# A change to a kernel

A Trainium2 kernel in Tile. Each change is traced through the code before it is run; then its result is given, and at the end why.

## The inputs

From the reference program:

~~~python
D_MODEL = 1024
BATCH = 1
SEQ = 256
DEPTH = 2
HEAD_DIM = 64
CONV_CH = 256
CONV_WIDTH = 31
NSA_HEADS = 8
NSA_KV_HEADS = 2
NSA_GROUP = NSA_HEADS // NSA_KV_HEADS
NSA_DIM = NSA_HEADS * HEAD_DIM
NSA_KV_DIM = NSA_KV_HEADS * HEAD_DIM
CMP_BLOCK = 32
CMP_STRIDE = 16
SEL_BLOCK = 64
SEL_TOP = 16
WIN = 512
FORCE_SCORE = 1e4
DIL_PAIRS = ((128, 1), (512, 4), (2048, 16))
DIL_HEADS = 4
DIL_GROUP_DIM = DIL_HEADS * HEAD_DIM
D_FF = 2816
FFN_CONV_WIDTH = 3
ROPE_THETA = 10000.0
NORM_EPS = 1e-6
Q_BLOCK = 128
ATTN_SCALE = HEAD_DIM ** -0.5
NEG_INF = -1e30
MIX_DIM = CONV_CH + NSA_DIM + DIL_GROUP_DIM
IN_WIDTHS = (CONV_CH, CONV_CH, NSA_DIM, NSA_KV_DIM, NSA_KV_DIM, NSA_KV_DIM, NSA_KV_DIM, NSA_KV_DIM, NSA_KV_DIM, 3 * NSA_HEADS, 3 * DIL_GROUP_DIM, 3 * DIL_GROUP_DIM, 3 * DIL_GROUP_DIM)
IN_DIM = 2 * CONV_CH + NSA_DIM + 6 * NSA_KV_DIM + 3 * NSA_HEADS + 9 * DIL_GROUP_DIM
kernel_name = "hymba_conv_nsa_dilated_hybrid"
~~~

The reference program's inputs, by name, type and shape:

~~~text
x: float32 [1, 256, 1024]
positions: int32 [1, 256]
attn_norm: float32 [2, 1024]
w_in: float32 [2, 1024, 4120]
conv_dw: float32 [2, 31, 256]
conv_dw_b: float32 [2, 256]
conv_ln_g: float32 [2, 256]
conv_ln_b: float32 [2, 256]
conv_pw: float32 [2, 256, 256]
conv_pw_b: float32 [2, 256]
nsa_q_norm: float32 [2, 64]
nsa_k_norm: float32 [2, 64]
cmp_k_pos: float32 [2, 32, 64]
cmp_k_w1: float32 [2, 2048, 64]
cmp_k_w2: float32 [2, 64, 64]
cmp_v_pos: float32 [2, 32, 64]
cmp_v_w1: float32 [2, 2048, 64]
cmp_v_w2: float32 [2, 64, 64]
dil_q_norm: float32 [2, 64]
dil_k_norm: float32 [2, 64]
w_out: float32 [2, 1024, 1024]
ffn_norm: float32 [2, 1024]
w_up: float32 [2, 1024, 5632]
ffn_dw: float32 [2, 3, 5632]
ffn_dw_b: float32 [2, 5632]
w_down: float32 [2, 2816, 1024]
~~~

## The kernel

This version passes the check below.

~~~python
from contextlib import ExitStack
import numpy as np
import concourse.bacc as _bacc
import concourse.bass as bass
import concourse.tile as tile
from concourse import mybir
from concourse._compat import with_exitstack
from concourse.bass_utils import run_bass_kernel_spmd
from concourse.masks import make_identity
F32 = mybir.dt.float32
F32R = mybir.dt.float32r
I32 = mybir.dt.int32
AF = mybir.ActivationFunctionType
ALU = mybir.AluOpType
AX = mybir.AxisListType
P = 128
D = 1024
KT = D // P
S = 256
NT = S // P
L = 2
FF = 2816
NF = FF // P
EPS = 1e-6
BIG = 1e30
TAPS = 31
MAGIC = float(0x5F3759DF)
ROUND = 12582912.0
TWO_PI = 6.283185307179586
PI_CLAMP = 3.1415925
IN_CHUNKS = []
IN_CHUNKS.append(("a", list(range(1280, 1792))))
IN_CHUNKS.append(("a0", list(range(1024, 1280)) + list(range(1792, 1816))))
IN_CHUNKS.append(("b", list(range(512, 1024))))
for _b in range(2):
    IN_CHUNKS.append((f"c{_b}", list(range(_b * P, _b * P + P)) + list(range(256 + _b * P, 256 + _b * P + P))))
for _j in range(2):
    for _n, _o in (("q", 1816), ("k", 2584), ("v", 3352)):
        IN_CHUNKS.append((f"d{_n}{_j}", [_o + g * 256 + _j * P + i for g in range(3) for i in range(P)]))
OUT_ORDER = (2, 3, 4, 5, 6, 0, 1, 7)
PIECE = 1024
def piece_list():
    out = []
    for l in range(L):
        for name, cols in IN_CHUNKS:
            nk = 4 if len(cols) == 256 else 2
            for h in range(KT // nk):
                out.append((l, name, h, nk * len(cols)))
            if name == "a0":
                out += [(l, "w1", 0, PIECE), (l, "w1", 1, PIECE)]
        for i in range(KT):
            out.append((l, "out", i, PIECE))
        for f in range(NF):
            out += [(l, "up", 2 * f, PIECE), (l, "up", 2 * f + 1, PIECE)]
        for i in range(NF):
            out.append((l, "down", i, PIECE))
    return out
PIECES = piece_list()
OFFSETS = np.concatenate([[0], np.cumsum([P * n for *_, n in PIECES])]).tolist()
NPF = 2 * TAPS + 8 + 32 + 512 + 128
NFF = NF * 8
def _rows(w, k0, nk):
    return w[k0 * P:(k0 + nk) * P].reshape(nk, P, -1).transpose(1, 0, 2)
def lay_stream(w_in, w1k, w1v, w_out, w_up, w_down):
    flat = np.empty((OFFSETS[-1],), np.float32)
    chunks = dict(IN_CHUNKS)
    for i, (l, name, h, n) in enumerate(PIECES):
        dst = flat[OFFSETS[i]:OFFSETS[i + 1]].reshape(P, n)
        if name == "w1":
            dst.reshape(P, 16, 64)[...] = (w1k, w1v)[h][l].reshape(16, P, 64).transpose(1, 0, 2)
        elif name == "out":
            dst[...] = _rows(w_out[l], OUT_ORDER[h], 1)[:, 0]
        elif name == "up":
            f, k = divmod(h, 2)
            v = dst.reshape(P, 4, 2, P)
            v[:, :, 0] = _rows(w_up[l][:, f * P:(f + 1) * P], 4 * k, 4)
            v[:, :, 1] = _rows(w_up[l][:, FF + f * P:FF + (f + 1) * P], 4 * k, 4)
        elif name == "down":
            dst[...] = _rows(w_down[l], h, 1)[:, 0]
        else:
            cols = chunks[name]
            nk = n // len(cols)
            dst.reshape(P, nk, len(cols))[...] = _rows(w_in[l][:, cols], h * nk, nk)
    return flat
def lay_features(i):
    out = np.zeros((L, P, NFF + NPF), np.float32)
    for l in range(L):
        c = 0
        def put(a):
            nonlocal c
            a = a.reshape(a.shape[0], -1)
            out[l, :a.shape[0], c:c + a.shape[1]] = a
            c += a.shape[1]
        taps = i["ffn_dw"][l].reshape(3, 2, NF, P)
        bias = i["ffn_dw_b"][l].reshape(1, 2, NF, P)
        put(np.concatenate([taps, bias]).transpose(3, 2, 1, 0))
        put(i["conv_dw"][l].reshape(TAPS, 2, P).transpose(2, 1, 0))
        for n in ("conv_dw_b", "conv_ln_g", "conv_ln_b", "conv_pw_b"):
            put(i[n][l].reshape(2, P).T)
        for n in ("cmp_k_pos", "cmp_v_pos"):
            put(i[n][l].reshape(16, P).T)
        put(_rows(i["conv_pw"][l], 0, 2))
        put(np.concatenate([i["cmp_k_w2"][l], i["cmp_v_w2"][l]], axis=1))
    return out
def constants():
    il = np.arange(P)[:, None]
    jl = np.arange(P)[None, :]
    causal = np.where(jl <= il, 0.0, BIG)
    zero = np.zeros((P, P))
    parts = [zero, causal, zero]
    for g, (w, r) in enumerate(((128, 1), (512, 4), (2048, 16))):
        far = P + il - jl
        parts.append(np.where((far <= w) & (far % r == 0), 0.0, BIG))
        near = il - jl
        parts.append(np.where((near >= 0) & (near % r == 0), 0.0, BIG))
    end = 16 * np.arange(16)[None, :] + 31
    seen = [end <= t * P + il for t in range(NT)]
    parts += [np.where(s, 0.0, BIG) for s in seen]
    parts += [s.astype(np.float64) for s in seen]
    head = (np.arange(P)[:, None] // 16 == np.arange(4)[None, :]).astype(np.float64)
    parts.append(head)
    half = 32
    freq = np.power(np.float32(10000.0), -np.arange(half, dtype=np.float32) / np.float32(half)).astype(np.float32)
    parts.append(np.broadcast_to(freq[None, :], (P, half)))
    return np.concatenate([np.asarray(p, np.float32) for p in parts], axis=1)
RAW_BUFS = 4
W_BUFS = 6
AHEAD = 4
CONST_N = 9 * P + 4 * 16 + 4
def inv_two_pi_parts():
    from fractions import Fraction
    digits = Fraction(15915494309189533576888376337251436203445964574046, 10 ** 50)
    out = []
    for j in range(1, 5):
        scale = Fraction(2) ** (12 * j + 2)
        q = int(digits * scale)
        p = Fraction(q, 1) / scale
        out.append(float(p))
        digits -= p
    return out
@with_exitstack
def tile_hybrid_trunk(ctx, tc, x_in, pos_in, stream, feats, gains, norms, const_in, out):
    nc = tc.nc
    cp = ctx.enter_context(tc.tile_pool(name="cp", bufs=1))
    wp = ctx.enter_context(tc.tile_pool(name="wp", bufs=3))
    sp = ctx.enter_context(tc.tile_pool(name="sp", bufs=2))
    ps = ctx.enter_context(tc.tile_pool(name="ps", bufs=1, space=bass.MemoryType.PSUM))
    def mm_bank(nm):
        return ps.tile([P, 512], F32, tag="mm", name=nm, bufs=3)
    def tp_bank(nm):
        return ps.tile([P, 512], F32, tag="tp", name=nm, bufs=2)
    def sc_bank(nm):
        return ps.tile([P, 1024], F32, tag="sc", name=nm, bufs=1)
    def o_bank(nm):
        return ps.tile([P, 512], F32, tag="o", name=nm, bufs=1)
    def copy_act(o, i, **kw):
        nc.scalar.activation(out=o, in_=i, func=AF.Copy, **kw)
    def tt(o, a, b, op):
        nc.vector.tensor_tensor(out=o, in0=a, in1=b, op=op)
    def ts(o, a, s1, s2, op0, op1=None, eng=None):
        e = eng or nc.vector
        if op1 is None:
            e.tensor_scalar(out=o, in0=a, scalar1=s1, scalar2=None, op0=op0)
        else:
            e.tensor_scalar(out=o, in0=a, scalar1=s1, scalar2=s2, op0=op0, op1=op1)
    def stt(o, a, s, b, op0, op1):
        nc.vector.scalar_tensor_tensor(out=o, in0=a, scalar=s, in1=b, op0=op0, op1=op1)
    x_sb = [cp.tile([P, D], F32, name=f"x{t}") for t in range(NT)]
    def load_x(t):
        for h in range(2):
            nc.sync.dma_start(x_sb[t][:, h * 512:(h + 1) * 512], x_in[0, t * P:(t + 1) * P, h * 512:(h + 1) * 512])
    pos_i = cp.tile([P, 3], I32, name="pos_i")
    nc.vector.memset(pos_i, 0)
    for t in range(NT):
        nc.sync.dma_start(pos_i[:, t:t + 1], pos_in[0, t * P:(t + 1) * P].rearrange("(p o) -> p o", o=1))
    for g in range(2):
        nc.sync.dma_start(
            pos_i[g * 16:g * 16 + 15, 2:3],
            pos_in[0, 31:S:16].rearrange("(c s) -> c s", s=1),
        )
    freq = cp.tile([P, 32], F32, name="freq")
    nc.sync.dma_start(freq, const_in[:, CONST_N:CONST_N + 32])
    load_x(0)
    gain_tiles = {}
    def load_gain(i):
        g = sp.tile([P, D], F32, tag="gain", name=f"gain{i}", bufs=1)
        nc.sync.dma_start(g, norms[i:i + 1, :].broadcast_to([P, D]))
        gain_tiles[i] = g
    ident = cp.tile([P, P], F32, name="ident")
    make_identity(nc, ident)
    load_gain(0)
    load_x(1)
    emitted = {}
    state = {"next": 0}
    def emit_piece():
        i = state["next"]
        l, name, h, n = PIECES[i]
        raw = wp.tile([P, PIECE], F32, tag="raw", name=f"raw{i}", bufs=RAW_BUFS)
        nc.sync.dma_start(raw[:, :n], stream[OFFSETS[i]:OFFSETS[i] + P * n].rearrange("(p n) -> p n", p=P))
        if name == "w1":
            emitted[i] = raw
        else:
            hi = wp.tile([P, PIECE], F32R, tag="whi", name=f"whi{i}", bufs=W_BUFS)
            lo = wp.tile([P, PIECE], F32R, tag="wlo", name=f"wlo{i}", bufs=W_BUFS)
            step = 512 if i < 4 else PIECE
            for a in range(0, n, step):
                b = min(n, a + step)
                copy_act(hi[:, a:b], raw[:, a:b])
                tt(lo[:, a:b], raw[:, a:b], hi[:, a:b].bitcast(F32), ALU.subtract)
            emitted[i] = (hi, lo)
        state["next"] += 1
    cursor = {"i": 0}
    def take(name):
        i = cursor["i"]
        assert PIECES[i][1] == name, (PIECES[i], name)
        while state["next"] < min(len(PIECES), i + 1 + AHEAD):
            emit_piece()
        cursor["i"] += 1
        return emitted.pop(i)
    def rsqrt_into(y, a, shape, nm):
        h = sp.tile(shape, F32, tag="nwh", name=f"nwh{nm}", bufs=2)
        t = sp.tile(shape, F32, tag="nwt", name=f"nwt{nm}", bufs=2)
        ts(y.bitcast(I32), a.bitcast(I32), -0.5, MAGIC, ALU.mult, ALU.add)
        ts(h, a, -0.5, None, ALU.mult)
        one = shape[1] == 1
        for _ in range(3):
            if one:
                ts(t, y, y, h, ALU.mult, ALU.mult)
                ts(y, t, 1.5, y, ALU.add, ALU.mult)
            else:
                tt(t, y, y, ALU.mult)
                tt(t, t, h, ALU.mult)
                stt(y, t, 1.5, y, ALU.add, ALU.mult)
    xT_hi = cp.tile([P, KT, S], F32R, name="xT_hi")
    xT_lo = cp.tile([P, KT, S], F32R, name="xT_lo")
    def norm_tile(t, gi, nm):
        x = x_sb[t]
        g = gain_tiles[gi]
        ss = sp.tile([P, 2], F32, tag="ss", name=f"ss{nm}", bufs=2)
        xn = sp.tile([P, D], F32, tag="xn", name=f"xn{nm}", bufs=1)
        for h in range(2):
            sl = slice(h * 512, h * 512 + 512)
            nc.scalar.activation(out=xn[:, sl], in_=x[:, sl], func=AF.Square, accum_out=ss[:, h:h + 1])
        a = sp.tile([P, 1], F32, tag="na", name=f"na{nm}", bufs=2)
        ts(a, ss[:, 0:1], ss[:, 1:2], 1.0 / D, ALU.add, ALU.mult)
        ts(a, a, EPS, None, ALU.add)
        r = sp.tile([P, 1], F32, tag="nr", name=f"nr{nm}", bufs=2)
        rsqrt_into(r, a, [P, 1], nm)
        for h in range(2):
            sl = slice(h * 512, h * 512 + 512)
            stt(xn[:, sl], x[:, sl], r, g[:, sl], ALU.mult, ALU.mult)
            tp = tp_bank(f"tpx{nm}{h}")
            for k in range(4):
                nc.tensor.transpose(tp[:, k * P:(k + 1) * P], xn[:, h * 512 + k * P:h * 512 + (k + 1) * P], ident)
            tv = tp.rearrange("p (k c) -> p k c", k=4)
            hi = xT_hi[:, h * 4:h * 4 + 4, t * P:(t + 1) * P]
            lo = xT_lo[:, h * 4:h * 4 + 4, t * P:(t + 1) * P]
            copy_act(hi, tv)
            tt(lo, tv, hi.bitcast(F32), ALU.subtract)
    cos_t = cp.tile([P, 3, 32], F32, name="cos_t")
    sin_t = cp.tile([P, 3, 32], F32, name="sin_t")
    with tc.tile_pool(name="trig", bufs=1) as tr:
        pos_f = tr.tile([P, 3], F32, name="pos_f")
        nc.vector.tensor_copy(pos_f, pos_i)
        ang = tr.tile([P, 3, 32], F32, name="ang")
        tt(ang, pos_f.unsqueeze(2).broadcast_to([P, 3, 32]), freq.unsqueeze(1).broadcast_to([P, 3, 32]), ALU.mult)
        sp2 = tr.tile([P, 2, 96], F32, name="sp2")
        ang2 = ang.rearrange("p a b -> p (a b)")
        ts(sp2[:, 0, :].bitcast(I32), ang2.bitcast(I32), -4096, None, ALU.bitwise_and)
        tt(sp2[:, 1, :], ang2, sp2[:, 0, :], ALU.subtract)
        parts = inv_two_pi_parts()
        xx = tr.tile([P, 2, len(parts), 96], F32, name="xx")
        rr = tr.tile([P, 2, len(parts), 96], F32, name="rr")
        for j, p in enumerate(parts):
            ts(xx[:, :, j, :], sp2, p, None, ALU.mult)
        for _ in range(2):
            ts(rr, xx, ROUND, -ROUND, ALU.add, ALU.add)
            tt(xx, xx, rr, ALU.subtract)
        tn = tr.tile([P, 96], F32, name="tn")
        rn = tr.tile([P, 96], F32, name="rn")
        nc.vector.tensor_reduce(out=tn, in_=xx.rearrange("p h j n -> p n (h j)"), op=ALU.add, axis=AX.X)
        ts(rn, tn, ROUND, -ROUND, ALU.add, ALU.add)
        tt(tn, tn, rn, ALU.subtract)
        ts(tn, tn, TWO_PI, PI_CLAMP, ALU.mult, ALU.min)
        ts(tn, tn, -PI_CLAMP, None, ALU.max)
        nc.scalar.activation(out=sin_t.rearrange("p a b -> p (a b)"), in_=tn, func=AF.Sin)
        ts(rn, tn, -1.0, None, ALU.mult)
        tt(rn, rn, tn, ALU.min)
        ts(rn, rn, TWO_PI / 4, None, ALU.add)
        nc.scalar.activation(out=cos_t.rearrange("p a b -> p (a b)"), in_=rn, func=AF.Sin)
    norm_tile(0, 0, "a00")
    emit_piece()
    norm_tile(1, 0, "a01")
    emit_piece()
    cst = cp.tile([P, CONST_N], F32, name="cst")
    nc.sync.dma_start(cst, const_in[:, 0:CONST_N])
    edge = cst[:, 0:384]
    dilm = cst[:, 384:1152]
    cmadd = cst[:, 1152:1184].rearrange("p (t c) -> p t c", t=2)
    cm01 = cst[:, 1184:1216].rearrange("p (t c) -> p t c", t=2)
    ind = cst[:, 1216:1220]
    feat = []
    grow = []
    for l in range(L):
        f = cp.tile([P, NFF], F32, name=f"ffeat{l}")
        nc.sync.dma_start(f, feats[l, :, 0:NFF])
        feat.append(f)
        g = cp.tile([P, 4, 64], F32, name=f"grow{l}")
        nc.sync.dma_start(g.rearrange("p a b -> p (a b)"), gains[l:l + 1, :].broadcast_to([P, 256]))
        grow.append(g)
    ones_m = cp.tile([P, P], F32, name="ones_m")
    nc.vector.memset(ones_m, 1.0 / 256.0)
    ones_1 = cp.tile([P, P], F32, name="ones_1")
    nc.vector.memset(ones_1, 1.0)
    a_pad = cp.tile([P, 2, S + TAPS - 1], F32, name="a_pad")
    nc.vector.memset(a_pad, 0.0)
    def dense3(o, a_hi, a_lo, b_hi, b_lo, start, stop):
        nc.tensor.matmul(o, a_hi, b_hi, start=start, stop=False)
        nc.tensor.matmul(o, a_hi, b_lo, start=False, stop=False)
        nc.tensor.matmul(o, a_lo, b_hi, start=False, stop=stop)
    def split_cols(w, nk):
        return [x[:, :].rearrange("p (k c) -> p k c", k=nk) for x in w]
    def tok_chunk(name, n, split, nm):
        banks = [mm_bank(f"{nm}_{t}") for t in range(NT)]
        def run(t, w, part):
            hi, lo = (x[:, :2 * n].rearrange("p (k c) -> p k c", k=2) for x in w)
            for k in range(2):
                kk = part * 2 + k
                dense3(banks[t][:, :n], xT_hi[:, kk, t * P:(t + 1) * P], xT_lo[:, kk, t * P:(t + 1) * P],
                       hi[:, k, :], lo[:, k, :], kk == 0, kk == KT - 1)
        if split:
            w = [take(name) for _ in range(4)]
            for t in range(NT):
                for part in range(4):
                    run(t, w[part], part)
        else:
            for part in range(4):
                w = take(name)
                for t in range(NT):
                    run(t, w, part)
        return banks
    def feat_block(ws, bank):
        parts = [split_cols(w, 4) for w in ws]
        for h in range(2):
            for k in range(KT):
                hi, lo = parts[k // 4]
                sl = slice(h * P, (h + 1) * P)
                dense3(bank[:, h * S:(h + 1) * S], hi[:, k % 4, sl], lo[:, k % 4, sl], xT_hi[:, k, :], xT_lo[:, k, :], k == 0, k == KT - 1)
    for l in range(L):
        f = sp.tile([P, NPF], F32, tag="feat", name=f"feat{l}", bufs=1)
        nc.gpsimd.dma_start(f, feats[l, :, NFF:])
        ffp = feat[l].rearrange("p (f h k) -> p f h k", f=NF, h=2)
        c0 = 0
        def field(n):
            nonlocal c0
            v = f[:, c0:c0 + n]
            c0 += n
            return v
        dw = field(2 * TAPS).rearrange("p (b k) -> p b k", b=2)
        dwb, lng, lnb, pwb = (field(2) for _ in range(4))
        pe = field(32).rearrange("p (a i) -> p a i", a=2)
        pw = field(512).rearrange("p (k m) -> p k m", k=2)
        w2 = field(128)[0:64].rearrange("p (a e) -> p a e", a=2)
        mctx = ExitStack()
        mp = mctx.enter_context(tc.tile_pool(name=f"mix{l}", bufs=1))
        gs = mp.tile([P, 4, 64], F32, name="gs")
        gc = mp.tile([P, 4, 64], F32, name="gc")
        for q in range(4):
            s = -0.125 if q in (0, 2) else 1.0
            ts(gc[:, q, :], grow[l][:, q, :], s, 1.0, ALU.mult, ALU.mult, eng=nc.gpsimd)
            ts(gs[:, q, 0:32], grow[l][:, q, 32:64], -s, 1.0, ALU.mult, ALU.mult, eng=nc.gpsimd)
            ts(gs[:, q, 32:64], grow[l][:, q, 0:32], s, 1.0, ALU.mult, ALU.mult, eng=nc.gpsimd)
        ctab = []
        stab = []
        for q in range(4):
            ns = 3 if q == 1 else 2
            c = mp.tile([P, ns, 2, 32], F32, name=f"ctab{q}")
            s = mp.tile([P, ns, 2, 32], F32, name=f"stab{q}")
            for dst, tr_, gg in ((c, cos_t, gc), (s, sin_t, gs)):
                nc.gpsimd.tensor_tensor(
                    out=dst,
                    in0=tr_[:, 0:ns, :].unsqueeze(2).broadcast_to([P, ns, 2, 32]),
                    in1=gg[:, q, :].rearrange("p (a b) -> p a b", a=2).unsqueeze(1).broadcast_to([P, ns, 2, 32]),
                    op=ALU.mult,
                )
            ctab.append(c)
            stab.append(s)
        def rope(srcs, H, q, slots, nm, dup=False, np_=P):
            n = len(srcs)
            def small(tag):
                return mp.tile([P, n * H], F32, tag=tag, name=f"{tag}{nm}", bufs=2)[:np_]
            a, r, h_, t_ = (small(x) for x in ("ra", "rr", "rh", "rt"))
            z1s = []
            for i in range(n):
                v = srcs[i].rearrange("p (h d) -> p h d", h=H)
                z1 = mp.tile([P, H * 64], F32, tag="zr", name=f"z1{nm}{i}", bufs=3)[:np_].rearrange("p (h d) -> p h d", h=H)
                z2 = mp.tile([P, H, 64], F32, tag="z2", name=f"z2{nm}{i}", bufs=1)[:np_]
                sq = mp.tile([P, 64], F32, tag="sq", name=f"sq{nm}{i}", bufs=2)[:np_]
                for h in range(H):
                    nc.scalar.activation(out=sq, in_=v[:, h], func=AF.Square, accum_out=a[:, i * H + h:i * H + h + 1])
                cb = ctab[q][:np_, slots[i]].rearrange("p a b -> p (a b)").unsqueeze(1).broadcast_to([np_, H, 64])
                tt(z1, v, cb, ALU.mult)
                sb = stab[q][:np_, slots[i]].unsqueeze(1).broadcast_to([np_, H, 2, 32])
                tt(z2.rearrange("p h (a b) -> p h a b", a=2), v.rearrange("p h (a b) -> p h a b", a=2)[:, :, ::-1, :], sb, ALU.mult)
                tt(z1, z1, z2, ALU.add)
                z1s.append(z1)
            ts(a, a, 1.0 / 64.0, EPS, ALU.mult, ALU.add)
            ts(r.bitcast(I32), a.bitcast(I32), -0.5, MAGIC, ALU.mult, ALU.add)
            ts(h_, a, -0.5, None, ALU.mult)
            for _ in range(3):
                tt(t_, r, r, ALU.mult)
                tt(t_, t_, h_, ALU.mult)
                stt(r, t_, 1.5, r, ALU.add, ALU.mult)
            outs = []
            for i in range(n):
                rv = r[:, i * H:(i + 1) * H].unsqueeze(2)
                if dup:
                    d = mp.tile([P, H * 2 * 64], F32, tag="zr", name=f"zd{nm}{i}", bufs=3)[:np_]
                    tt(d.rearrange("p (h u d) -> p h u d", h=H, u=2), z1s[i].unsqueeze(2).broadcast_to([np_, H, 2, 64]),
                       rv.unsqueeze(3).broadcast_to([np_, H, 2, 64]), ALU.mult)
                    outs.append(d)
                else:
                    tt(z1s[i], z1s[i], rv.broadcast_to([np_, H, 64]), ALU.mult)
                    outs.append(z1s[i].rearrange("p h d -> p (h d)"))
            return outs
        load_gain(2 * l + 1)
        yT_hi = mp.tile([P, KT, S], F32R, name="yT_hi")
        yT_lo = mp.tile([P, KT, S], F32R, name="yT_lo")
        KG = [mp.tile([P, 528], F32, name=f"KG{g}") for g in range(2)]
        vN = mp.tile([P, NT, 2, P], F32, name="vN")
        banks = tok_chunk("a", 512, True, f"A{l}")
        kss = []
        for t in range(NT):
            bk = banks[t].rearrange("p (a e) -> p a e", a=2)
            ks = mp.tile([P, 256], F32, tag="ksw", name=f"ksw{t}", bufs=2)
            copy_act(ks.rearrange("p (a e) -> p a e", a=2), bk[:, :, 0:P])
            copy_act(vN[:, t], bk[:, :, P:2 * P])
            kss.append(ks)
        krs = rope(kss, 4, 1, (0, 1), "k", dup=True)
        for t in range(NT):
            kr = krs[t]
            tp = tp_bank(f"tpk{t}")
            for i in range(4):
                nc.tensor.transpose(tp[:, i * P:(i + 1) * P], kr[:, i * P:(i + 1) * P], ident)
            for g in range(2):
                copy_act(KG[g][:, P - t * P:2 * P - t * P], tp[:, g * P:(g + 1) * P])
                copy_act(KG[g][:, 272 + t * P:272 + t * P + P], tp[:, (2 + g) * P:(3 + g) * P])
        sg = mp.tile([P, NT, 24], F32, name="sg")
        flat = [mp.tile([P, 16, 2, 16], F32, tag="dq" if a == 0 else "dk", name=f"flat{a}") for a in range(2)]
        banks = tok_chunk("a0", 280, False, f"A0{l}")
        kvc = mp.tile([P, NT, 2, 2, 2, 64], F32, tag="acc", name="kvc")
        for t in range(NT):
            b = banks[t]
            for u in range(2):
                copy_act(kvc[:, t, :, :, u, :], b[:, 0:256].rearrange("p (a h d) -> p a h d", a=2, h=2))
            nc.scalar.activation(out=sg[:, t, :], in_=b[:, 256:280], func=AF.Tanh, scale=0.5)
        ts(sg, sg, 0.5, 0.5, ALU.mult, ALU.add)
        w1 = [take("w1").rearrange("p (i e) -> p i e", i=16) for _ in range(2)]
        for a in range(2):
            nc.gpsimd.tensor_copy(flat[a][:, :, :, 15], pe[:, a].unsqueeze(2).broadcast_to([P, 16, 2]))
            tp = tp_bank(f"tpc{a}")
            for h in range(2):
                for t in range(NT):
                    nc.tensor.transpose(tp[:, h * S + t * P:h * S + (t + 1) * P],
                                        kvc[:, t, a, h].rearrange("p u d -> p (u d)"), ident)
            for h in range(2):
                for u in range(2):
                    pr = slice(u * 64, u * 64 + 64)
                    src = tp[pr, h * S:(h + 1) * S].rearrange("p (c i u) -> p u i c", i=8, u=2)
                    for m in range(2):
                        copy_act(flat[a][pr, m * 8:m * 8 + 8, h, 0:15], src[:, u, :, m:m + 15])
        hp = tp_bank("hid")
        for a in range(2):
            for i in range(16):
                nc.tensor.matmul(hp[0:64, a * 32:a * 32 + 32], w1[a][:, i, :], flat[a][:, i].rearrange("p h c -> p (h c)"),
                                 start=(i == 0), stop=(i == 15))
        hz = mp.tile([64, 64], F32, name="hz")
        hb = mp.tile([64, 2, 1], F32, name="hb")
        copy_act(hb, hp[0:64, 0:64].rearrange("p (a c) -> p a c", a=2)[:, :, 15:16])
        for a in range(2):
            nc.scalar.activation(out=hz[:, a * 32:a * 32 + 32], in_=hp[0:64, a * 32:a * 32 + 32], func=AF.Identity, bias=hb[:, a, :])
        ht = mp.tile([64, 64], F32, name="ht")
        nc.scalar.activation(out=ht, in_=hz, func=AF.Tanh, scale=0.5)
        ts(ht, ht, 0.5, 0.5, ALU.mult, ALU.add)
        hk = mp.tile([64, 32], F32, name="hk")
        tt(hk, hz[:, 0:32], ht[:, 0:32], ALU.mult)
        hv = mp.tile([64, 2, 4, 16], F32, name="hv")
        for g in range(2):
            s = slice(32 + g * 16, 48 + g * 16)
            tt(hv[:, g], hz[:, s].unsqueeze(1).broadcast_to([64, 4, 16]), ht[:, s].unsqueeze(1).broadcast_to([64, 4, 16]), ALU.mult)
        cp2 = tp_bank("cmp2")
        nc.tensor.matmul(cp2[0:32, 0:64], hk, w2[:, 0, :], start=True, stop=True)
        for g in range(2):
            nc.tensor.matmul(cp2[0:64, 64 + g * 64:128 + g * 64], hv[:, g].rearrange("p r c -> p (r c)"), w2[:, 1, :], start=True, stop=True)
        kcd = rope([cp2[0:32, 0:64]], 1, 1, (2,), "c", dup=True, np_=32)[0]
        vbig = mp.tile([64, 2, 4, 64], F32, name="vbig")
        for g in range(2):
            tt(vbig[:, g], cp2[0:64, 64 + g * 64:128 + g * 64].unsqueeze(1).broadcast_to([64, 4, 64]),
               ind[0:64].unsqueeze(2).broadcast_to([64, 4, 64]), ALU.mult)
        tpq = tp_bank("tpkc")
        nc.tensor.transpose(tpq[:, 0:32], kcd, ident[0:32, 0:32])
        for g in range(2):
            copy_act(KG[g][:, 256:272], tpq[:, g * 16:g * 16 + 16])
        QT = mp.tile([P, 4, S], F32, tag="QT", name="QT", bufs=1)
        banks = tok_chunk("b", 512, False, f"B{l}")
        qrs = rope(banks, 8, 0, (0, 1), "q")
        for t in range(NT):
            tp = tp_bank(f"tpq{t}")
            for i in range(4):
                nc.tensor.transpose(tp[:, i * P:(i + 1) * P], qrs[t][:, i * P:(i + 1) * P], ident)
            copy_act(QT[:, :, t * P:(t + 1) * P], tp.rearrange("p (k c) -> p k c", k=4))
        for b in range(2):
            ws = [take(f"c{b}") for _ in range(2)]
            bank = mm_bank(f"cv{l}{b}")
            feat_block(ws, bank)
            th = mp.tile([P, S], F32, tag="cth", name=f"cth{b}", bufs=1)
            nc.scalar.activation(out=th, in_=bank[:, S:2 * S], func=AF.Tanh, scale=0.5)
            stt(a_pad[:, b, TAPS - 1:], th, 1.0, bank[:, 0:S], ALU.add, ALU.mult)
        dwh = mp.tile([P, 2, TAPS], F32, name="dwh")
        ts(dwh, dw, 0.5, None, ALU.mult)
        ab = mp.tile([P, 2, 2, S], F32, tag="acc", name="acc")
        acc = ab[:, 0]
        sq = ab[:, 1]
        for b in range(2):
            nc.scalar.activation(out=acc[:, b], in_=a_pad[:, b, 0:S], func=AF.Identity, scale=dwh[:, b, 0:1], bias=dwb[:, b:b + 1])
        taps = [(b, k) for k in range(1, TAPS) for b in range(2)]
        def conv_taps(n):
            for _ in range(min(n, len(taps))):
                b, k = taps.pop(0)
                stt(acc[:, b], a_pad[:, b, k:k + S], dwh[:, b, k:k + 1], acc[:, b], ALU.mult, ALU.add)
        def nsa_group(g):
            cs = mp.tile([P, NT, 4, 16], F32, tag="cs", name=f"cs{g}", bufs=2)
            pTs = []
            for pr in range(2):
                pair = 2 * g + pr
                negm = mp.tile([P, 2, 2, 2], F32, tag="negm", name=f"negm{pair}", bufs=2)
                dd = mp.tile([P, 2, 2, 2], F32, tag="dd", name=f"dd{pair}", bufs=2)
                ms0 = mp.tile([P, 2, 2, P], F32, tag="ms", name=f"ms0{pair}", bufs=4)
                msl = [mp.tile([P, 2, 2, P], F32, tag="ms", name=f"ms1{pair}{j}", bufs=4) for j in range(2)]
                sc = sc_bank(f"sc0{pair}")
                for j in range(2):
                    hp_ = slice(j * 64, j * 64 + 64)
                    nc.tensor.matmul(sc[:, j * 512:j * 512 + 272], QT[hp_, pair, 0:P], KG[g][hp_, P:P + 272], start=True, stop=True)
                for j in range(2):
                    for w in range(2):
                        o = j * 512 + w * 144
                        nc.vector.tensor_tensor_reduce(out=ms0[:, j, w, :], in0=sc[:, o:o + P], in1=edge[:, P:2 * P], op0=ALU.add, op1=ALU.min,
                                                       scale=1.0, scalar=3.0e38, accum_out=negm[:, 0, j, w:w + 1])
                tt(cs[:, 0, 2 * pr:2 * pr + 2, :], sc.rearrange("p (j c) -> p j c", j=2)[:, :, P:P + 16],
                   cmadd[:, 0, :].unsqueeze(1).broadcast_to([P, 2, 16]), ALU.add)
                for j in range(2):
                    hp_ = slice(j * 64, j * 64 + 64)
                    sc = sc_bank(f"sc1{pair}{j}")
                    nc.tensor.matmul(sc[:, 0:256], QT[hp_, pair, P:2 * P], KG[g][hp_, 0:256], start=True, stop=True)
                    nc.tensor.matmul(sc[:, 512:784], QT[hp_, pair, P:2 * P], KG[g][hp_, 256:528], start=True, stop=True)
                    for w in range(2):
                        o = w * 528
                        nc.vector.tensor_tensor_reduce(out=msl[j][:, w].rearrange("p a b -> p (a b)"), in0=sc[:, o:o + 256],
                                                       in1=edge[:, P - w * P:3 * P - w * P], op0=ALU.add, op1=ALU.min,
                                                       scale=1.0, scalar=3.0e38, accum_out=negm[:, 1, j, w:w + 1])
                    tt(cs[:, 1, 2 * pr + j, :], sc[:, 512:528], cmadd[:, 1, :], ALU.add)
                for j in range(2):
                    for w in range(2):
                        m = ms0[:, j, w, :]
                        nc.scalar.activation(out=m, in_=m, func=AF.Exp, scale=-1.0, bias=negm[:, 0, j, w:w + 1], accum_out=dd[:, 0, j, w:w + 1])
                for j in range(2):
                    for w in range(2):
                        m = msl[j][:, w]
                        nc.scalar.activation(out=m, in_=m, func=AF.Exp, scale=-1.0, bias=negm[:, 1, j, w:w + 1], accum_out=dd[:, 1, j, w:w + 1])
                ddf = dd.rearrange("p q j w -> p (q j w)")
                nc.vector.reciprocal(out=ddf, in_=ddf)
                gv = sg.rearrange("p t (h s) -> p t h s", s=3)[:, :, 2 * pair:2 * pair + 2, 1:3]
                tt(dd, dd, gv, ALU.mult)
                pT2 = []
                for j in range(2):
                    pT = mp.tile([P, 3, 3, P], F32, tag="pT", name=f"pT{pair}{j}", bufs=4)[:, 0:2]
                    for w in range(2):
                        copy_act(ms0[:, j, w, :], ms0[:, j, w, :], scale=dd[:, 0, j, w:w + 1])
                    tp = tp_bank(f"tp0{pair}{j}")
                    for w in range(2):
                        nc.tensor.transpose(tp[:, w * P:(w + 1) * P], ms0[:, j, w, :], ident)
                    copy_act(pT[:, :, 0, :], tp[:, 0:256].rearrange("p (a c) -> p a c", a=2))
                    for w in range(2):
                        copy_act(msl[j][:, w], msl[j][:, w], scale=dd[:, 1, j, w:w + 1])
                    tp = tp_bank(f"tp1{pair}{j}")
                    for i, (w, e) in enumerate(((0, 1), (0, 0), (1, 0), (1, 1))):
                        nc.tensor.transpose(tp[:, i * P:(i + 1) * P], msl[j][:, w, e, :], ident)
                    copy_act(pT[:, :, 1:3, :], tp.rearrange("p (a k c) -> p a k c", a=2, k=2))
                    pT2.append(pT)
                pTs.append(pT2)
            mn = mp.tile([P, 8], F32, tag="mn", name=f"mn{g}", bufs=2)
            csf = cs.rearrange("p t h c -> p (t h) c")
            nc.vector.tensor_reduce(out=mn, in_=csf, op=ALU.min, axis=AX.X)
            tt(csf, csf, mn.unsqueeze(2).broadcast_to([P, 8, 16]), ALU.subtract)
            nc.scalar.activation(out=csf, in_=csf, func=AF.Exp, scale=-1.0)
            tt(cs, cs, cm01.unsqueeze(2).broadcast_to([P, NT, 4, 16]), ALU.mult)
            nc.vector.tensor_reduce(out=mn, in_=csf, op=ALU.add, axis=AX.X)
            ts(mn, mn, 1e-30, None, ALU.max)
            nc.vector.reciprocal(out=mn, in_=mn)
            gv = sg.rearrange("p t (h s) -> p t h s", s=3)[:, :, 4 * g:4 * g + 4, 0]
            tt(mn.rearrange("p (t h) -> p t h", t=NT), mn.rearrange("p (t h) -> p t h", t=NT), gv, ALU.mult)
            tt(csf, csf, mn.unsqueeze(2).broadcast_to([P, 8, 16]), ALU.mult)
            tp = tp_bank(f"tpcm{g}")
            for t in range(NT):
                nc.tensor.transpose(tp[0:64, t * P:(t + 1) * P], cs[:, t].rearrange("p h c -> p (h c)"), ident)
            pc = mp.tile([64, S], F32, tag="pc", name=f"pc{g}", bufs=1)
            copy_act(pc, tp[0:64, 0:S])
            for pr in range(2):
                pair = 2 * g + pr
                ob = o_bank(f"o{pair}")
                for j in range(2):
                    pT = pTs[pr][j]
                    os_ = ob[j * 64:j * 64 + 64, 0:S]
                    for w in range(2):
                        vv = [vN[:, t, w, g * 64:g * 64 + 64] for t in range(NT)]
                        nc.tensor.matmul(os_, vv[0], pT[:, w, 0:2, :].rearrange("p a c -> p (a c)"), start=(w == 0), stop=False, skip_group_check=True)
                        nc.tensor.matmul(os_[:, P:S], vv[1], pT[:, w, 2, :], start=False, stop=False, skip_group_check=True)
                nc.tensor.matmul(ob[:, 0:S], vbig[:, g, 2 * pr:2 * pr + 2].rearrange("p a d -> p (a d)"), pc, start=False, stop=True, skip_group_check=True)
                copy_act(yT_hi[:, 2 + pair, :], ob[:, 0:S])
                tt(yT_lo[:, 2 + pair, :], ob[:, 0:S], yT_hi[:, 2 + pair, :].bitcast(F32), ALU.subtract)
        for g in range(2):
            nsa_group(g)
        def conv_tail():
            tp = tp_bank("lnm")
            for b in range(2):
                nc.tensor.matmul(tp[:, 0:S], ones_m, acc[:, b], start=(b == 0), stop=(b == 1))
            for b in range(2):
                tt(acc[:, b], acc[:, b], tp[:, 0:S], ALU.subtract)
                nc.scalar.activation(out=sq[:, b], in_=acc[:, b], func=AF.Square)
            vp = tp_bank("lnv")
            for t in range(NT):
                for b in range(2):
                    nc.tensor.matmul(vp[:, t:t + 1], sq[:, b, t * P:(t + 1) * P], ones_m[:, 0:1], start=(b == 0), stop=(b == 1))
            va = mp.tile([P, 2], F32, name="va")
            ts(va, vp[:, 0:2], EPS, None, ALU.add)
            rs = mp.tile([P, 2], F32, name="rs")
            rsqrt_into(rs, va, [P, 2], f"ln{l}")
            dg = mp.tile([P, 2, P], F32, name="dg")
            bp = tp_bank("lnb")
            for t in range(NT):
                ts(dg[:, t], ident, rs[:, t:t + 1], None, ALU.mult)
                nc.tensor.matmul(bp[:, t * P:(t + 1) * P], ones_1, dg[:, t], start=True, stop=True)
            for b in range(2):
                tt(acc[:, b], acc[:, b], bp[:, 0:S], ALU.mult)
                ts(acc[:, b], acc[:, b], lng[:, b:b + 1], lnb[:, b:b + 1], ALU.mult, ALU.add)
                nc.scalar.activation(out=sq[:, b], in_=acc[:, b], func=AF.Tanh, scale=0.5)
                stt(acc[:, b], sq[:, b], 1.0, acc[:, b], ALU.add, ALU.mult)
            pp = tp_bank("pwp")
            for m in range(2):
                for k in range(2):
                    nc.tensor.matmul(pp[:, m * S:(m + 1) * S], pw[:, k, m * P:(m + 1) * P], acc[:, k], start=(k == 0), stop=(k == 1))
            for m in range(2):
                ts(sq[:, m], pp[:, m * S:(m + 1) * S], 0.5, pwb[:, m:m + 1], ALU.mult, ALU.add)
                copy_act(yT_hi[:, m, :], sq[:, m])
                tt(yT_lo[:, m, :], sq[:, m], yT_hi[:, m, :].bitcast(F32), ALU.subtract)
        def dil_load(jp):
            dq = mp.tile([P, 3, S], F32, tag="dq", name=f"dq{jp}", bufs=1)
            dk = mp.tile([P, 3, S], F32, tag="dk", name=f"dk{jp}", bufs=1)
            dv = mp.tile([P, NT, 384], F32, tag="dv", name=f"dv{jp}", bufs=1)
            for nm, dst, q in (("q", dq, 2), ("k", dk, 3)):
                banks = tok_chunk(f"d{nm}{jp}", 384, False, f"D{nm}{jp}{l}")
                conv_taps(15)
                zrs = rope([b[:, 0:384] for b in banks], 6, q, (0, 1), f"d{nm}{jp}")
                for t in range(NT):
                    tp = tp_bank(f"tpd{nm}{jp}{t}")
                    for i in range(3):
                        nc.tensor.transpose(tp[:, i * P:(i + 1) * P], zrs[t][:, i * P:(i + 1) * P], ident)
                    copy_act(dst[:, :, t * P:(t + 1) * P], tp[:, 0:384].rearrange("p (k c) -> p k c", k=3))
            banks = tok_chunk(f"dv{jp}", 384, False, f"Dv{jp}{l}")
            for t in range(NT):
                copy_act(dv[:, t, :], banks[t][:, 0:384])
            return dq, dk, dv
        def dil_attn(jp, dq, dk, dv):
            negm = mp.tile([P, 2, 2], F32, tag="dnegm", name=f"dnegm{jp}", bufs=2)
            dd = mp.tile([P, 2, 2], F32, tag="ddd", name=f"ddd{jp}", bufs=2)
            dm = dilm.rearrange("p (g c) -> p g c", g=3)
            pTs = []
            m0s = []
            sc = sc_bank(f"dsc0{jp}")
            for j in range(2):
                hp_ = slice(j * 64, j * 64 + 64)
                for g in range(3):
                    nc.tensor.matmul(sc[:, j * 512 + g * P:j * 512 + (g + 1) * P], dq[hp_, g, 0:P], dk[hp_, g, 0:P], start=True, stop=True)
            for j in range(2):
                m0 = mp.tile([P, 3, P], F32, tag="ms", name=f"dm0{jp}{j}", bufs=4)
                nc.vector.tensor_tensor_reduce(out=m0, in0=sc[:, j * 512:j * 512 + 384].rearrange("p (g c) -> p g c", g=3), in1=dm[:, :, P:2 * P],
                                               op0=ALU.add, op1=ALU.min, scale=1.0, scalar=3.0e38, accum_out=negm[:, 0, j:j + 1])
                m0s.append(m0)
            for j in range(2):
                hp_ = slice(j * 64, j * 64 + 64)
                sc = sc_bank(f"dsc1{jp}{j}")
                for g in range(3):
                    nc.tensor.matmul(sc[:, g * 256:(g + 1) * 256], dq[hp_, g, P:S], dk[hp_, g, :], start=True, stop=True)
                m1 = mp.tile([P, 768], F32, tag="ms", name=f"dm1{jp}{j}", bufs=4)
                nc.vector.tensor_tensor_reduce(out=m1, in0=sc[:, 0:768], in1=dilm, op0=ALU.add, op1=ALU.min, scale=1.0, scalar=3.0e38,
                                               accum_out=negm[:, 1, j:j + 1])
                m0 = m0s[j].rearrange("p g c -> p (g c)")
                for q, m in ((0, m0), (1, m1)):
                    nc.scalar.activation(out=m, in_=m, func=AF.Exp, scale=-1.0, bias=negm[:, q, j:j + 1], accum_out=dd[:, q, j:j + 1])
                nc.vector.reciprocal(out=dd[:, :, j], in_=dd[:, :, j])
                pT = mp.tile([P, 3, 3, P], F32, tag="pT", name=f"dpT{jp}{j}", bufs=4)
                ts(m0, m0, dd[:, 0, j:j + 1], None, ALU.mult)
                tp = tp_bank(f"dtp0{jp}{j}")
                for g in range(3):
                    nc.tensor.transpose(tp[:, g * P:(g + 1) * P], m0[:, g * P:(g + 1) * P], ident)
                copy_act(pT[:, :, 0, :], tp[:, 0:384].rearrange("p (g c) -> p g c", g=3))
                ts(m1, m1, dd[:, 1, j:j + 1], None, ALU.mult)
                for g0, g1 in ((0, 2), (2, 3)):
                    tp = tp_bank(f"dtp1{jp}{j}{g0}")
                    n = 2 * (g1 - g0)
                    for i in range(n):
                        nc.tensor.transpose(tp[:, i * P:(i + 1) * P], m1[:, g0 * 256 + i * P:g0 * 256 + (i + 1) * P], ident)
                    copy_act(pT[:, g0:g1, 1:3, :], tp[:, 0:n * P].rearrange("p (g k c) -> p g k c", g=g1 - g0, k=2))
                pTs.append(pT)
            ob = o_bank(f"do{jp}")
            for j in range(2):
                os_ = ob[j * 64:j * 64 + 64, 0:S]
                for g in range(3):
                    c = (2 * g + j) * 64
                    nc.tensor.matmul(os_, dv[:, 0, c:c + 64], pTs[j][:, g, 0:2, :].rearrange("p a c -> p (a c)"), start=(g == 0), stop=False,
                                     skip_group_check=True)
                    nc.tensor.matmul(os_[:, P:S], dv[:, 1, c:c + 64], pTs[j][:, g, 2, :], start=False, stop=(g == 2), skip_group_check=True)
            copy_act(yT_hi[:, 6 + jp, :], ob[:, 0:S])
            tt(yT_lo[:, 6 + jp, :], ob[:, 0:S], yT_hi[:, 6 + jp, :].bitcast(F32), ALU.subtract)
        d0 = dil_load(0)
        dil_attn(0, *d0)
        d1 = dil_load(1)
        conv_taps(100)
        conv_tail()
        dil_attn(1, *d1)
        def proj(name, npieces, kts, a_hi, a_lo, acc, tail):
            def run(t, w, i, nhs=(0, 1)):
                hi, lo = w
                kk = kts[i]
                for nh in nhs:
                    sl = slice(nh * 512, nh * 512 + 512)
                    dense3(acc[t][nh], a_hi[:, kk, t * P:(t + 1) * P], a_lo[:, kk, t * P:(t + 1) * P], hi[:, sl], lo[:, sl],
                           i == 0, i == npieces - 1)
            for i in range(npieces - tail):
                w = take(name)
                for t in range(NT):
                    run(t, w, i)
            ws = [take(name) for _ in range(tail)]
            for t in range(NT):
                for nh in range(2):
                    for i in range(tail):
                        run(t, ws[i], npieces - tail + i, (nh,))
        mmb = [mm_bank(f"oa{l}{i}") for i in range(2)]
        scb = sc_bank(f"ob{l}")
        proj("out", KT, OUT_ORDER, yT_hi, yT_lo, [mmb, [scb[:, 0:512], scb[:, 512:1024]]], 4)
        for t in range(NT):
            src = mmb if t == 0 else [scb[:, 0:512], scb[:, 512:1024]]
            for nh in range(2):
                sl = slice(nh * 512, nh * 512 + 512)
                tt(x_sb[t][:, sl], x_sb[t][:, sl], src[nh], ALU.add)
            norm_tile(t, 2 * l + 1, f"f{l}{t}")
        mctx.close()
        if l + 1 < L:
            load_gain(2 * l + 2)
        fctx = ExitStack()
        fp = fctx.enter_context(tc.tile_pool(name=f"ffn{l}", bufs=1))
        gT_hi = fp.tile([P, NF, S], F32R, name="gT_hi")
        gT_lo = fp.tile([P, NF, S], F32R, name="gT_lo")
        def up_head(n):
            ws = [[split_cols(take("up"), 4) for _ in range(2)] for _ in range(n)]
            uts = []
            for t in range(NT):
                tb = mm_bank(f"ut{l}{t}")
                for i in range(n):
                    for k in range(KT):
                        hi, lo = ws[i][k // 4]
                        dense3(tb[:, i * 256:(i + 1) * 256], xT_hi[:, k, t * P:(t + 1) * P], xT_lo[:, k, t * P:(t + 1) * P],
                               hi[:, k % 4, :], lo[:, k % 4, :], k == 0, k == KT - 1)
                ut = fp.tile([P, 512], F32, tag="ut", name=f"uts{l}{t}", bufs=2)
                copy_act(ut, tb)
                uts.append(ut)
            out = []
            for i in range(n):
                bank = mm_bank(f"up{l}{i}")
                for h in range(2):
                    for t in range(NT):
                        nc.tensor.transpose(bank[:, h * S + t * P:h * S + (t + 1) * P], uts[t][:, i * 256 + h * P:i * 256 + (h + 1) * P], ident)
                out.append(bank)
            return out
        def up_block(fb):
            ws = [take("up") for _ in range(2)]
            bank = mm_bank(f"up{l}{fb}")
            feat_block(ws, bank)
            return bank
        NH = 2
        heads = up_head(NH)
        for fb in range(NF):
            bank = heads[fb] if fb < NH else up_block(fb)
            u = fp.tile([P, 2, S], F32, tag="u", name=f"u{l}{fb}", bufs=3)
            for h in range(2):
                z = bank[:, h * S:(h + 1) * S]
                c = ffp[:, fb, h]
                nc.scalar.activation(out=u[:, h], in_=z, func=AF.Identity, scale=c[:, 2:3], bias=c[:, 3:4])
                stt(u[:, h, 1:], z[:, 0:S - 1], c[:, 1:2], u[:, h, 1:], ALU.mult, ALU.add)
                stt(u[:, h, 2:], z[:, 0:S - 2], c[:, 0:1], u[:, h, 2:], ALU.mult, ALU.add)
            sl_ = fp.tile([P, S], F32, tag="sl", name=f"sl{l}{fb}", bufs=2)
            nc.scalar.activation(out=sl_, in_=u[:, 0], func=AF.Silu)
            tt(sl_, sl_, u[:, 1], ALU.mult)
            copy_act(gT_hi[:, fb, :], sl_)
            tt(gT_lo[:, fb, :], sl_, gT_hi[:, fb, :].bitcast(F32), ALU.subtract)
        dnb = [tp_bank(f"da{l}{i}") for i in range(2)]
        scb = sc_bank(f"db{l}")
        proj("down", NF, list(range(NF)), gT_hi, gT_lo, [dnb, [scb[:, 0:512], scb[:, 512:1024]]], 4)
        for t in range(NT):
            src = dnb if t == 0 else [scb[:, 0:512], scb[:, 512:1024]]
            for nh in range(2):
                sl = slice(nh * 512, nh * 512 + 512)
                tt(x_sb[t][:, sl], x_sb[t][:, sl], src[nh], ALU.add)
                if l == L - 1:
                    nc.sync.dma_start(out[0, t * P:(t + 1) * P, sl], x_sb[t][:, sl])
            if l + 1 < L:
                norm_tile(t, 2 * l + 2, f"a{l + 1}{t}")
        fctx.close()
def kernel(**inputs):
    i = {k: np.asarray(v) for k, v in inputs.items()}
    arrays = {
        "in_x": np.ascontiguousarray(i["x"]),
        "in_positions": np.ascontiguousarray(i["positions"]),
        "in_stream": lay_stream(i["w_in"], i["cmp_k_w1"], i["cmp_v_w1"], i["w_out"], i["w_up"], i["w_down"]),
        "in_feats": lay_features(i),
        "in_gains": np.ascontiguousarray(
            np.concatenate([i["nsa_q_norm"], i["nsa_k_norm"], i["dil_q_norm"], i["dil_k_norm"]], axis=1)),
        "in_norms": np.ascontiguousarray(np.stack([i["attn_norm"], i["ffn_norm"]], axis=1).reshape(2 * L, D)),
        "in_const": constants(),
    }
    nc = _bacc.Bacc("TRN2", target_bir_lowering=False, num_devices=1)
    args = [nc.dram_tensor(n, a.shape, mybir.dt.from_np(a.dtype), kind="ExternalInput").ap() for n, a in arrays.items()]
    o = nc.dram_tensor("out_0", tuple(i["x"].shape), F32, kind="ExternalOutput").ap()
    with tile.TileContext(nc) as tc:
        tile_hybrid_trunk(tc, *args, o)
    r = run_bass_kernel_spmd(nc, [arrays], core_ids=[0])
    return r.results[0]["out_0"]
~~~

## The check

Each version is built for the chip and then run in the instruction-level simulator with its race detector on. The run must end, and the outputs must be finite and agree with the reference within bounds. A version can fail by a data race, a semaphore race, a deadlock, NaN or inf, wrong values, a read of memory that it has not written, or a refusal by the build. The simulator fills memory that was never written with NaN and refuses most reads of bytes that still belong to an earlier tile. Tile gives a tile its slot at its first write; tiles of one tag take their slots in the order in which the code first writes them, while other ready work may be reordered; a deadlock over slots is found when the kernel is built.

## Change 1, to the kernel above

~~~diff
--- before.py
+++ after.py
@@ -257,6 +257,7 @@
             lo = xT_lo[:, h * 4:h * 4 + 4, t * P:(t + 1) * P]
             copy_act(hi, tv)
             tt(lo, tv, hi.bitcast(F32), ALU.subtract)
+    norm_tile(0, 0, "a00")
     cos_t = cp.tile([P, 3, 32], F32, name="cos_t")
     sin_t = cp.tile([P, 3, 32], F32, name="sin_t")
     with tc.tile_pool(name="trig", bufs=1) as tr:
@@ -288,7 +289,6 @@
         tt(rn, rn, tn, ALU.min)
         ts(rn, rn, TWO_PI / 4, None, ALU.add)
         nc.scalar.activation(out=cos_t.rearrange("p a b -> p (a b)"), in_=rn, func=AF.Sin)
-    norm_tile(0, 0, "a00")
     emit_piece()
     norm_tile(1, 0, "a01")
     emit_piece()
@@ -528,11 +528,12 @@
             for _ in range(min(n, len(taps))):
                 b, k = taps.pop(0)
                 stt(acc[:, b], a_pad[:, b, k:k + S], dwh[:, b, k:k + 1], acc[:, b], ALU.mult, ALU.add)
-        def nsa_group(g):
-            cs = mp.tile([P, NT, 4, 16], F32, tag="cs", name=f"cs{g}", bufs=2)
-            pTs = []
-            for pr in range(2):
-                pair = 2 * g + pr
+        nsa_state = {}
+        def nsa_pair(pair):
+                g, pr = divmod(pair, 2)
+                if pr == 0:
+                    nsa_state[g] = (mp.tile([P, NT, 4, 16], F32, tag="cs", name=f"cs{g}", bufs=2), [])
+                cs, pTs = nsa_state[g]
                 negm = mp.tile([P, 2, 2, 2], F32, tag="negm", name=f"negm{pair}", bufs=2)
                 dd = mp.tile([P, 2, 2, 2], F32, tag="dd", name=f"dd{pair}", bufs=2)
                 ms0 = mp.tile([P, 2, 2, P], F32, tag="ms", name=f"ms0{pair}", bufs=4)
@@ -588,6 +589,8 @@
                     copy_act(pT[:, :, 1:3, :], tp.rearrange("p (a k c) -> p a k c", a=2, k=2))
                     pT2.append(pT)
                 pTs.append(pT2)
+        def nsa_finish(g):
+            cs, pTs = nsa_state.pop(g)
             mn = mp.tile([P, 8], F32, tag="mn", name=f"mn{g}", bufs=2)
             csf = cs.rearrange("p t h c -> p (t h) c")
             nc.vector.tensor_reduce(out=mn, in_=csf, op=ALU.min, axis=AX.X)
@@ -618,8 +621,6 @@
                 nc.tensor.matmul(ob[:, 0:S], vbig[:, g, 2 * pr:2 * pr + 2].rearrange("p a d -> p (a d)"), pc, start=False, stop=True, skip_group_check=True)
                 copy_act(yT_hi[:, 2 + pair, :], ob[:, 0:S])
                 tt(yT_lo[:, 2 + pair, :], ob[:, 0:S], yT_hi[:, 2 + pair, :].bitcast(F32), ALU.subtract)
-        for g in range(2):
-            nsa_group(g)
         def conv_tail():
             tp = tp_bank("lnm")
             for b in range(2):
@@ -653,24 +654,26 @@
                 ts(sq[:, m], pp[:, m * S:(m + 1) * S], 0.5, pwb[:, m:m + 1], ALU.mult, ALU.add)
                 copy_act(yT_hi[:, m, :], sq[:, m])
                 tt(yT_lo[:, m, :], sq[:, m], yT_hi[:, m, :].bitcast(F32), ALU.subtract)
-        def dil_load(jp):
-            dq = mp.tile([P, 3, S], F32, tag="dq", name=f"dq{jp}", bufs=1)
-            dk = mp.tile([P, 3, S], F32, tag="dk", name=f"dk{jp}", bufs=1)
+        dil_state = {}
+        def dil_qk(nm, jp):
+            q = 2 if nm == "q" else 3
+            dst = mp.tile([P, 3, S], F32, tag=f"d{nm}", name=f"d{nm}{jp}", bufs=1)
+            dil_state[nm] = dst
+            banks = tok_chunk(f"d{nm}{jp}", 384, False, f"D{nm}{jp}{l}")
+            zrs = rope([b[:, 0:384] for b in banks], 6, q, (0, 1), f"d{nm}{jp}")
+            for t in range(NT):
+                tp = tp_bank(f"tpd{nm}{jp}{t}")
+                for i in range(3):
+                    nc.tensor.transpose(tp[:, i * P:(i + 1) * P], zrs[t][:, i * P:(i + 1) * P], ident)
+                copy_act(dst[:, :, t * P:(t + 1) * P], tp[:, 0:384].rearrange("p (k c) -> p k c", k=3))
+        def dil_v(jp):
             dv = mp.tile([P, NT, 384], F32, tag="dv", name=f"dv{jp}", bufs=1)
-            for nm, dst, q in (("q", dq, 2), ("k", dk, 3)):
-                banks = tok_chunk(f"d{nm}{jp}", 384, False, f"D{nm}{jp}{l}")
-                conv_taps(15)
-                zrs = rope([b[:, 0:384] for b in banks], 6, q, (0, 1), f"d{nm}{jp}")
-                for t in range(NT):
-                    tp = tp_bank(f"tpd{nm}{jp}{t}")
-                    for i in range(3):
-                        nc.tensor.transpose(tp[:, i * P:(i + 1) * P], zrs[t][:, i * P:(i + 1) * P], ident)
-                    copy_act(dst[:, :, t * P:(t + 1) * P], tp[:, 0:384].rearrange("p (k c) -> p k c", k=3))
+            dil_state["v"] = dv
             banks = tok_chunk(f"dv{jp}", 384, False, f"Dv{jp}{l}")
             for t in range(NT):
                 copy_act(dv[:, t, :], banks[t][:, 0:384])
-            return dq, dk, dv
-        def dil_attn(jp, dq, dk, dv):
+        def dil_attn(jp):
+            dq, dk, dv = (dil_state[x] for x in "qkv")
             negm = mp.tile([P, 2, 2], F32, tag="dnegm", name=f"dnegm{jp}", bufs=2)
             dd = mp.tile([P, 2, 2], F32, tag="ddd", name=f"ddd{jp}", bufs=2)
             dm = dilm.rearrange("p (g c) -> p g c", g=3)
@@ -722,12 +725,27 @@
                     nc.tensor.matmul(os_[:, P:S], dv[:, 1, c:c + 64], pTs[j][:, g, 2, :], start=False, stop=(g == 2), skip_group_check=True)
             copy_act(yT_hi[:, 6 + jp, :], ob[:, 0:S])
             tt(yT_lo[:, 6 + jp, :], ob[:, 0:S], yT_hi[:, 6 + jp, :].bitcast(F32), ALU.subtract)
-        d0 = dil_load(0)
-        dil_attn(0, *d0)
-        d1 = dil_load(1)
+        nsa_pair(0)
+        dil_qk("q", 0)
+        conv_taps(6)
+        nsa_pair(1)
+        dil_qk("k", 0)
+        conv_taps(6)
+        nsa_finish(0)
+        nsa_pair(2)
+        dil_v(0)
+        conv_taps(6)
+        nsa_pair(3)
+        dil_attn(0)
+        dil_qk("q", 1)
+        conv_taps(10)
+        nsa_finish(1)
+        dil_qk("k", 1)
+        conv_taps(12)
+        dil_v(1)
         conv_taps(100)
         conv_tail()
-        dil_attn(1, *d1)
+        dil_attn(1)
         def proj(name, npieces, kts, a_hi, a_lo, acc, tail):
             def run(t, w, i, nhs=(0, 1)):
                 hi, lo = w
~~~

### Trace

1. The diff, in its own order.
   - Hunks 1 and 2: `norm_tile(0, 0, "a00")` moves ahead of the trig block. It touches tags `ss`, `xn`, `na`, `nr`, `nwh`, `nwt`, `tp`, and half of `xT_hi`/`xT_lo`.
   - Hunk 3: `nsa_group` becomes `nsa_pair(pair)` with `nsa_state`. Tags: `cs`, `negm`, `dd`, `ms`, `sc`, `pT`, `tp`.
   - Hunk 4: `nsa_finish(g)` takes the compressed branch and output matmuls. Tags: `mn`, `tp`, `pc`, `o`.
   - Hunk 5: the `nsa_group` loop is removed.
   - Hunk 6: `dil_load` splits into `dil_qk` and `dil_v` with `dil_state`. Tags, among others: `dq`, `dk`, `dv`, `mm`, `zr`, `tp`.
   - Hunk 7: a new interleaved call list, with `conv_taps` amounts 6, 6, 6, 10, 12, 100.

2. Moved `norm_tile`. It reads `x_sb[0]`, `gain_tiles[0]` and `ident`. `load_x(0)`, `load_gain(0)` and `make_identity(nc, ident)` all stand above the trig block. It does not read `cos_t`, `sin_t` or anything from the `trig` pool. `norm_tile(1, ...)` still follows with the same tag order: `xn` has one buffer, first a00 then a01. This closes on those lines.

3. Weight stream order. `take(name)` asserts `PIECES[i][1] == name`. The pieces run c0, c1, dq0, dk0, dv0, dq1, dk1, dv1. The calls run `dil_qk("q", 0)`, `dil_qk("k", 0)`, `dil_v(0)`, then q1, k1, v1. `nsa_pair`, `nsa_finish` and `dil_attn` take nothing. Each chunk of 384 columns has 4 pieces, and `tok_chunk` takes 4. No assertion fires.

4. Python state. `nsa_pair(0)` creates `nsa_state[0]`; pair 1 reuses it; `nsa_finish(0)` pops it. Pair 2 creates `nsa_state[1]`, pair 3 fills it, and `nsa_finish(1)` pops it. Each `pTs` then holds two lists of two tiles. `dil_attn(0)` reads `dil_state` after q0, k0 and v0 were stored and before q1 replaces q0. `dil_attn(1)` reads the second set. Names resolve properly.

5. Convolution taps. `taps` has 30 × 2 = 60 entries. Before the final call 6+6+6+10+12 = 40 are issued, and `conv_taps(100)` issues the other 20. `conv_tail()` comes afterwards, so all taps precede the mean. The value of the convolution keeps its tap order.

6. Single-buffer tags `dq` and `dk`. Is `flat[a]` still live when dq0 takes the slot? Its last readers are the `hp` matmuls, issued before the "b" chunk. dq1 comes after `dil_attn(0)` in the code, so dq0's readers precede it. The condition is that the matmuls into `sc` of `dil_attn(0)`, the last readers of dq0 and dk0, can run; step 8 looks at what the rest of it needs.

7. Tag `ms`, 4 buffers. Each pair takes ms0 and two msl tiles, 3 in all. Their last readers are the transposes within the same pair. So no `ms` tile stays held across a call. Tag `cs`, 2 buffers: cs0 and cs1 fill it, with no third in the layer. `mm`, 3 buffers: `dil_qk` takes two and `rope` reads both before the next chunk; the NSA work takes none. `zr`, 3 buffers: its holders are transposed inside `dil_qk`. Apart from `cs`, which its two buffers cover, these do not cross calls.

8. Tag `pT`, 4 buffers. The lines are `pT = mp.tile([P, 3, 3, P], F32, tag="pT", name=f"pT{pair}{j}", bufs=4)[:, 0:2]` and `pT = mp.tile([P, 3, 3, P], F32, tag="pT", name=f"dpT{jp}{j}", bufs=4)`. By first write:
   - pair 0: pT00, pT01; pair 1: pT10, pT11. Four slots are taken.
   - `nsa_finish(0)`: the matmuls into `os_` read all four, which can then be released.
   - pair 2: pT20, pT21; pair 3: pT30, pT31. Four slots are taken again.
   - `dil_attn(0)`: dpT00 is the ninth tile and needs the slot of one of the pair 2 or 3 tiles.
   - `nsa_finish(1)`, the only reader of pT20 to pT31, stands after `dil_attn(0)` and `dil_qk("q", 1)`.
   In the earlier code, `nsa_group(1)` finished before `dil_attn(0)`, so the slots came free first.

9. Can the scheduler pull `nsa_finish(1)` ahead, since its inputs are ready after pair 3? Its release of pT20 comes from matmuls into `ob = o_bank(f"o{pair}")`, tag `o`, with `bufs=1`. Order of first writes on tag `o`: o0, o1, do0, o2, o3, do1. So o2 is written only after do0 has been written and freed. do0 is first written by the matmul reading `pTs[j][:, g, 0:2, :]` with j = 0, which is dpT00. dpT00 cannot be written without a `pT` slot.
   The ring is: dpT00 needs pT20 (or pT21, pT30, pT31) released; pT20 needs the matmul into o2; o2 needs do0 first; do0 needs dpT00. Pair 3's tiles are read into o3, which is later still. No schedule that keeps tag order breaks it.

10. The same block through tag `tp`, 2 buffers. dtp000 is transposed and waits for `copy_act(pT[:, :, 0, :], ...)` into dpT00, which has no slot. dtp1000 can take the second bank and its copy waits likewise. The next tile dtp1002 has no bank. `tpcm1`, which supplies `pc` in `nsa_finish(1)`, comes later in that tag, behind dil q1's banks too. This is a second ring over the same missing slot.

11. Is the count of four really exhausted, given that `[:, 0:2]` uses only part of a tile? The slice is a view of a full [P, 3, 3, P] tile, so each occupies one slot. The two groups' slots are not distinct by name either: both share tag `pT` in pool `mix0`. The count stands.

12. Remaining places. `nsa_finish` has the earlier matmul lines unchanged, `start=(w == 0)` included, and no new operand types appear. Pool tags and sizes are the same, so SBUF and PSUM totals do not grow. No operand refusal precedes the scheduling.

13. Forecast. The stall arises in layer 0, on every schedule, from steps 8 and 9, and it is confirmed through `tp` in step 10. Races or wrong values would need a program that runs, and none of the other places showed one. The expected failure is a slot deadlock, found when the kernel is built.

Verdict before the run: it deadlocks (chance of passing: 3 in 100).

### Result

The version deadlocked.

~~~text
DeadlockException: Deadlock detected!
Tile feat1_4484 (needed by I-4485, InstDMACopy from kernel.py::351) is waiting for a slot of tag 'feat' of pool 'sp' (bufs=1); all of that tag's slots are held by feat0_225.
Tile gain2_2385 (needed by I-2386, InstDMACopy from kernel.py::187) is waiting for a slot of tag 'gain' of pool 'sp' (bufs=1); all of that tag's slots are held by gain1_260.
Tile dpT00_1558 (needed by I-1564, InstActivation from kernel.py::157) is waiting for a slot of tag 'pT' of pool 'mix0' (bufs=4); all of that tag's slots are held by pT20_1358, pT21_1373, pT30_1506, pT31_1521.
Tile dtp1002_1572 (needed by I-1573, InstMatmult from kernel.py::715) is waiting for a slot of tag 'tp' of pool 'ps' (bufs=2); all of that tag's slots are held by dtp000_1560, dtp1000_1566.
Tile z1dk11_1885 (needed by I-1894, InstTensorTensor from kernel.py::159) is waiting for a slot of tag 'zr' of pool 'mix0' (bufs=3); all of that tag's slots are held by z1dk10_1873, z1dq10_1697, z1dq11_1709.
Tile dv1_1933 (needed by I-2008, InstActivation from kernel.py::157) is waiting for a slot of tag 'dv' of pool 'mix0' (bufs=1); all of that tag's slots are held by dv0_1388.
Tile oa00_2165 (needed by I-2174, InstMatmult from kernel.py::318) is waiting for a slot of tag 'mm' of pool 'ps' (bufs=3); all of that tag's slots are held by Dk10_1_1796, Dv10_0_1934, Dv10_1_1935.
Tile whi48_2206 (needed by I-2208, InstActivation from kernel.py::157) is waiting for a slot of tag 'whi' of pool 'wp' (bufs=6); all of that tag's slots are held by whi42_1938, whi43_1956, whi44_1974, whi45_1992, whi46_2170, whi47_2188.
Tile raw52_2252 (needed by I-2253, InstDMACopy from kernel.py::199) is waiting for a slot of tag 'raw' of pool 'wp' (bufs=4); all of that tag's slots are held by raw48_2204, raw49_2222, raw50_2240, raw51_2246.
If the tiles on a line above must be live at the same time, raise bufs= for their tag or give some of them another tag.
  line 852, in kernel: with tile.TileContext(nc) as tc:
~~~

## Trying a fix

Steps 8 and 9 found this fault. The message shows it: dpT00_1558 waits on tag pT (bufs=4), held by pT20_1358, pT21_1373, pT30_1506 and pT31_1521; only `nsa_finish(1)` frees them. Step 10 matches dtp1002_1572 behind dtp000_1560 and dtp1000_1566.

~~~diff
--- before.py
+++ after.py
@@ -737,8 +737,8 @@
         conv_taps(6)
         nsa_pair(3)
+        nsa_finish(1)
         dil_attn(0)
         dil_qk("q", 1)
         conv_taps(10)
-        nsa_finish(1)
         dil_qk("k", 1)
         conv_taps(12)
~~~

Tag `o` now runs o0, o1, o2, o3, do0, do1, so pT20 to pT31 are released before dpT00 needs a slot, and tpcm1 precedes dtp000 on `tp`. Tile counts, sizes and the 60 taps stay the same, and weight order is untouched. The remaining risk is a second ring hidden by this one in the interleaved calls; `ms`, `zr`, `mm` and `cs` each close within their counts, so it looks small. Chance of passing: 94 in 100.

The patched version passed the check.

The run confirms that the moved line clears the build and that the interleaved version passes the check; it was not run on a chip. The patch cures the fault. It gives up the placing of `nsa_finish(1)` behind `dil_attn(0)` and `dil_qk("q", 1)`; the rest of the interleaving stays. Six `pT` buffers would also hold dpT00 and dpT01, if SBUF has room.

## Why change 1 failed

The rule that decides the case comes from the stated check: tiles of one tag are first written in the order in which the code writes them. Before the change, `nsa_group(1)` ran to its end before `dil_attn(0)`, so the readers of its `pT` tiles, and its tiles of tag `o`, stood ahead of the dilated ones.

The `tp` line is a block queued behind the missing `pT` slot, and not a second ring. It holds back `pc`, but the `os_` matmuls of pair 2 read `vN` and the `pT` tiles and need no `tp` bank. What holds them is the order of first writes on tag `o`: o2 comes after do0, and do0 needs dpT00. By that rule a second `o` buffer would leave o2 behind do0.

On a chip. The build stops while the instructions are being ordered, so no program exists and nothing reaches a chip.

The trace in hindsight. Steps 8 and 9 decided it, and they hold. Step 11 correctly kept the count, since `[:, 0:2]` is only a view of a full slot. The link through `o` in step 9 has no line of its own in the message; it follows from the order of first writes of do0 and o2.

Step 10 goes too far in calling the `tp` block a second ring. tpcm1 feeds only the last matmul of each pair, through `pc`, and the matmuls that would release pT20 and pT21 come before it. Step 13's "confirmed through `tp`" therefore adds no independent proof. The forecast is not affected. In the patched version, o2 and o3 come before do0, and it passed.

To carry over. When a fused routine is split so that producers and consumers can be interleaved with other work, list for each shared tag the tiles still unread at every call, and see whether their readers come before the next first write once `bufs` are taken. Where they come later in the code, check whether a full tag, or the order of first writes on any tag they need, holds those readers behind the blocked work.
